# A change to a kernel

A Trainium2 kernel in Tile. Each change is traced through the code before it is run; then its result is given, and at the end why.

## The inputs

From the reference program:

~~~python
D_MODEL = 1024
BATCH = 1
SEQ = 256
DEPTH = 1
CHUNK = 64
D_CONV = D_MODEL
CONV_WIDTH = 31
D_SGU = D_MODEL
SGU_BLOCK = 128
SGU_GROUPS = 8
SGU_GROUP_DIM = D_SGU // SGU_GROUPS
D_IN = 2 * D_CONV + 2 * D_SGU + 2 * D_MODEL
SPLITS = (D_CONV, 2 * D_CONV, 2 * D_CONV + 2 * D_SGU, 2 * D_CONV + 2 * D_SGU + D_MODEL)
N_EXPERTS = 32
TOP_K = 4
D_EXPERT = D_MODEL
SWIGLU_LIMIT = 7.0
SWIGLU_ALPHA = 1.702
MOE_BLOCK = 128
LN_EPS = 1e-5
DEEPNORM_ALPHA = float((2 * DEPTH) ** 0.25)
DEEPNORM_BETA = float((8 * DEPTH) ** -0.25)
kernel_name = "hybrid_conv_sgu_moe_deepnorm_adaln"
_drawn_inputs = setup_inputs
def setup_inputs(seed: int = 0) -> dict:
    key = jax.random.key(seed)
    ks = jax.random.split(key, 32)
    L, D = DEPTH, D_MODEL
    return {
        "x": _normal(ks[0], (BATCH, SEQ, D), 1.0),
        "c": _normal(ks[1], (BATCH, D), 1.0),
        "w_mod": _normal(ks[2], (L, D, 6 * D), 0.5 * D ** -0.5),
        "b_mod": _normal(ks[3], (L, 6 * D), 0.02),
        "w_in": _normal(ks[4], (L, D, D_IN), D ** -0.5),
        "b_in": _normal(ks[5], (L, D_IN), 0.02),
        "conv_w": _normal(ks[6], (L, CONV_WIDTH, D_CONV), CONV_WIDTH ** -0.5),
        "conv_b": _normal(ks[7], (L, D_CONV), 0.02),
        "ln_a_g": 1.0 + _normal(ks[8], (L, D_CONV), 0.05),
        "ln_a_b": _normal(ks[9], (L, D_CONV), 0.02),
        "w_a": _normal(ks[10], (L, D_CONV, D), D_CONV ** -0.5),
        "b_a": _normal(ks[11], (L, D), 0.02),
        "ln_v_g": 1.0 + _normal(ks[12], (L, D_SGU), 0.05),
        "ln_v_b": _normal(ks[13], (L, D_SGU), 0.02),
        "w_s": _normal(ks[14], (L, SGU_GROUPS, SGU_BLOCK, SGU_BLOCK), SGU_BLOCK ** -0.5),
        "b_s": 1.0 + _normal(ks[15], (L, SGU_GROUPS, SGU_BLOCK), 0.1),
        "w_b": _normal(ks[16], (L, D_SGU, D), D_SGU ** -0.5),
        "b_b": _normal(ks[17], (L, D), 0.02),
        "w_out": _normal(ks[18], (L, D, D), DEEPNORM_BETA * D ** -0.5),
        "b_out": _normal(ks[19], (L, D), 0.02),
        "post1_g": 1.0 + _normal(ks[20], (L, D), 0.05),
        "post1_b": _normal(ks[21], (L, D), 0.02),
        "w_router": _normal(ks[22], (L, D, N_EXPERTS), D ** -0.5),
        "b_router": _normal(ks[23], (L, N_EXPERTS), 0.01),
        "w_gu": _normal(ks[24], (L, N_EXPERTS, D, 2 * D_EXPERT), D ** -0.5),
        "b_gu": _normal(ks[25], (L, N_EXPERTS, 2 * D_EXPERT), 0.02),
        "w_dn": _normal(ks[26], (L, N_EXPERTS, D_EXPERT, D), DEEPNORM_BETA * D_EXPERT ** -0.5),
        "b_dn": _normal(ks[27], (L, N_EXPERTS, D), 0.02),
        "post2_g": 1.0 + _normal(ks[28], (L, D), 0.05),
        "post2_b": _normal(ks[29], (L, D), 0.02),
    }
def setup_inputs(seed=0):
    import zlib
    import numpy as np
    out = dict(_drawn_inputs(seed))
    spreads = {}
    factors = {'b_mod': 4.417,
     'b_in': 8.0,
     'conv_b': 8.0,
     'ln_a_g': 24.209,
     'ln_a_b': 49.231,
     'b_a': 36.194,
     'ln_v_g': 25.128,
     'ln_v_b': 53.924,
     'b_s': 7.572,
     'b_b': 39.865,
     'b_out': 8.0,
     'b_router': 31.959,
     'b_gu': 26.384,
     'b_dn': 8.0,
     'post2_b': 2.931}
    for name, (base, spread) in spreads.items():
        noise = np.random.default_rng([zlib.crc32(name.encode()), seed]).standard_normal(out[name].shape)
        drawn = base * np.exp(spread * noise) if base else spread * noise
        out[name] = __import__('jax').numpy.asarray(drawn.astype(out[name].dtype))
    for name, factor in factors.items():
        out[name] = (out[name] * factor).astype(out[name].dtype)
    return out
~~~

## The kernel

This version passes the check below. Parts that the changes do not touch are left out, as marked.

~~~python
from contextlib import ExitStack
import concourse.bass as bass
import concourse.tile as tile
from concourse import mybir
from concourse.bass import ds
from concourse.masks import make_identity
from concourse._compat import with_exitstack
F32 = mybir.dt.float32
F32R = mybir.dt.float32r
I32 = mybir.dt.int32
U32 = mybir.dt.uint32
AF = mybir.ActivationFunctionType
# ... lines 13 to 15 left out
P = 128
T = 256
NT = 2
D = 1024
KC = 8
E = 32
# ... lines 22 to 25 left out
NSTATIC = 31
# ... lines 27 to 34 left out
NAT_V = (0, 2, 3)
NAT_U = (0, 2, 3)
NAT_G = (0, 2, 3)
NAT_B = ()
NAT_A = ()
NAT_O = ()
# ... lines 41 to 52 stand in the diff
    pe, ve, sc, gp, sp = nc.tensor, nc.vector, nc.scalar, nc.gpsimd, nc.sync
    const = ctx.enter_context(tc.tile_pool(name="const", bufs=1))
    rawp = ctx.enter_context(tc.tile_pool(name="rawp", bufs=N_RAW))
    hip = ctx.enter_context(tc.tile_pool(name="hip", bufs=N_HI))
    lop = ctx.enter_context(tc.tile_pool(name="lop", bufs=N_LO))
    a8 = ctx.enter_context(tc.tile_pool(name="a8", bufs=7))
    yap = ctx.enter_context(tc.tile_pool(name="yap", bufs=1))
    sm = ctx.enter_context(tc.tile_pool(name="sm", bufs=2))
# ... lines 61 to 63 left out
    rows = mix.enter_context(tc.tile_pool(name="rows", bufs=5))
    tmp = mix.enter_context(tc.tile_pool(name="tmpm", bufs=2))
    uid = [0]
    def nm(s):
        uid[0] += 1
        return f"{s}_{uid[0]}"
    def A8(shape, dt=F32, name="a8"):
        return a8.tile(shape, dt, name=nm(name), tag="a8")
    def BIG():
        return big.tile([P, D], F32, name=nm("big"), tag="big")
    def MS():
        return msp.tile([P, 512], F32, name=nm("ms"), tag="ms")
    def ROW(name, n=P):
        return rows.tile([n, D], F32, name=nm(name), tag="row")
    def f(t):
        return t.bitcast(F32)
    def split(src, hi, lo):
        sc.copy(hi, src)
        ve.tensor_tensor(lo, src, f(hi), op=ALU.subtract)
    def raw_tile():
        return rawp.tile([P, 2 * D], F32, name=nm("raw"), tag="raw")
    def bc_ap(ap, n):
        return bass.AP(tensor=ap.tensor, offset=ap.offset, ap=[[0, P], [1, n]])
    def bcast_pair(n0, n1, eng, t=None):
        t = A8([P, 2, D], name="pair") if t is None else t
        for i, n in enumerate((n0, n1)):
            eng.dma_start(t[:, i], bc_ap(a[n], D))
        return t
# ... lines 92 to 117 stand in the diff
        sp.dma_start(raw.rearrange("p (k c) -> p k c", k=2),
                     w[ci * 256:(ci + 1) * 256, c0:c0 + D].rearrange("(k p) c -> p k c", p=P))
        return raw
    seq = {}
    def push_block(key, w, c0, native):
        seq[key] = len(chunks)
        for ci in range(4):
            chunks.append(Chunk(lambda ci=ci: load_rows2(w, c0, ci), ci in native))
# ... lines 126 to 136 left out
    def expert_raw(j, i):
        if j < NSTATIC and i in XRAW and rawx:
            return rawx[0].tile([P, 2 * D], F32, name=nm("raw"), tag="rawx")
        return raw_tile()
    def load_gu(j, k):
        raw = expert_raw(j, k)
        if j == 0:
            src = a["w_gu"][0, 0, k * P:(k + 1) * P]
        else:
            src = a["w_gu"][0, ds(expert_reg(j), 1), k * P:(k + 1) * P].rearrange("o p c -> p (o c)")
        sp.dma_start(raw, src)
        return raw
    def load_dn(j, ci):
        raw = expert_raw(j, KC + ci)
        if j == 0:
            src = a["w_dn"][0, 0, ci * 256:(ci + 1) * 256].rearrange("(k p) c -> p k c", p=P)
        else:
            src = a["w_dn"][0, ds(expert_reg(j), 1), ci * 256:(ci + 1) * 256].rearrange("o (k p) c -> p (o k) c", p=P)
        sp.dma_start(raw.rearrange("p (k c) -> p k c", k=2), src)
        return raw
    def push_gu(j):
        seq["gu", j] = len(chunks)
        for k in range(KC):
            chunks.append(Chunk(lambda k=k: load_gu(j, k), k in NAT_E))
    def push_dn(j):
        seq["dn", j] = len(chunks)
        for ci in range(4):
            chunks.append(Chunk(lambda ci=ci: load_dn(j, ci), False))
# ... lines 165 to 171 left out
    ident = const.tile([P, P], F32, name="ident")
    make_identity(nc, ident)
    ones = const.tile([P, P], F32, name="ones")
    gp.memset(ones, 1.0)
    csil = tmp.tile([KC, P], F32, name="csil", tag="m2")
    sc.activation(csil, crow, AF.Silu)
    condT = const.tile([P, KC], F32, name="condT")
    pc = MS()
    pe.transpose(pc[:, :KC], csil, ident[:KC, :KC])
    ve.tensor_copy(condT, pc[:, :KC])
    def mod_chunk(part, k):
        raw = raw_tile()
        sp.dma_start(raw, a["w_mod"][0, k * P:(k + 1) * P, part * 2048:(part + 1) * 2048])
        return raw
    def mod_acc(part):
        acc = A8([P, 2048], name="macc")
        gp.memset(acc, 0.0)
        gp.dma_start(acc[0:1], a["b_mod"][0:1, part * 2048:(part + 1) * 2048])
        return acc
    def mod_add(acc, raw, k):
        ve.scalar_tensor_tensor(acc, raw, condT[:, k:k + 1], acc, op0=ALU.mult, op1=ALU.add)
# ... lines 193 to 196 left out
    prow = ROW("prow", NPAR)
# ... lines 198 to 205 left out
    gp.iota(jp, pattern=[[1, P]], base=0, channel_multiplier=-1, allow_small_or_imprecise_dtypes=True)
    iota_s = const.tile([P, P], F32, name="iota_s")
    gp.iota(iota_s, pattern=[[1, P]], base=1, channel_multiplier=0, allow_small_or_imprecise_dtypes=True)
    pio = const.tile([P, 1], F32, name="pio")
    gp.iota(pio, pattern=[[0, 1]], base=0, channel_multiplier=1, allow_small_or_imprecise_dtypes=True)
    eps = const.tile([P, 1], F32, name="eps")
    gp.memset(eps, LN_EPS)
# ... lines 213 to 215 left out
    gp.tensor_scalar(rep, rep, 0.0, None, op0=ALU.is_equal)
# ... lines 217 to 221 left out
    gp.tensor_scalar(triu, jp, 0.0, None, op0=ALU.is_ge)
    strict = const.tile([E, E], F32, name="strict")
    gp.tensor_scalar(strict, jp[:E, :E], 0.0, None, op0=ALU.is_gt)
    dshift = const.tile([P, P], F32, name="dshift")
    gp.tensor_tensor(dshift, jp, jp, op=ALU.mult)
    gp.tensor_scalar(dshift, dshift, 4096.0, None, op0=ALU.is_equal)
# ... lines 228 to 247 left out
        ve.tensor_scalar(dst, src, mu, rs, op0=ALU.subtract, op1=ALU.mult)
    def ln_affine(dst, src, g, b):
        mu, rs = ln_stats(src)
        ve.scalar_tensor_tensor(dst, src, mu, g, op0=ALU.subtract, op1=ALU.mult)
        ve.scalar_tensor_tensor(dst, dst, rs, b, op0=ALU.mult, op1=ALU.add)
    def ln_sum(dst, p_, scale, q_, junk):
        s1 = sm.tile([P, 1], F32, name=nm("s1"), tag="s1", bufs=4)
        ve.scalar_tensor_tensor(dst, p_, scale, q_, op0=ALU.mult, op1=ALU.add, accum_out=s1)
        ve.tensor_scalar(s1, s1, -1.0 / D, None, op0=ALU.mult)
        s2 = sm.tile([P, 1], F32, name=nm("s2"), tag="s2", bufs=4)
        sc.activation(junk, dst, AF.Square, bias=s1, scale=1.0, accum_out=s2)
        rs = sm.tile([P, 1], F32, name=nm("rs"), tag="rs")
        sc.activation(rs, s2, AF.Sqrt, bias=eps, scale=1.0 / D)
        ve.reciprocal(rs, rs)
        return s1, rs
    ps0, ps1 = BIG(), BIG()
    outs = [t_[:, n * 512:(n + 1) * 512] for t_ in (ps0, ps1) for n in range(2)]
    for k in range(KC):
        if k:
            raws.append(mod_chunk(0, k))
# ... lines 268 to 270 left out
        if k in MOD_DVE:
            mod_add(acc, raws[k], k)
            continue
        if k == KC - 1:
            for n in range(4):
                pe.matmul(outs[n], lhsT=ones, rhs=acc[:, n * 512:(n + 1) * 512], start=False, stop=False)
        for n in (2, 3, 0, 1):
            pe.matmul(outs[n], lhsT=condT[:, k:k + 1].to_broadcast([P, P]), rhs=raws[k][:, n * 512:(n + 1) * 512],
# ... lines 279 to 285 left out
    for kk in range(KC // 2):
        ps = MS()
        for i in range(2):
            k = kk * 2 + i
            for t in range(NT):
                pe.transpose(ps[:, i * T + t * P:i * T + (t + 1) * P], xs[:, t, k * P:(k + 1) * P], ident)
        k2s = slice(kk * 2, kk * 2 + 2)
        sc.copy(hT[:, k2s].rearrange("p k t -> p (k t)"), ps)
        split(hT[:, k2s], hT_hi[:, k2s], hT_lo[:, k2s])
    par = const.tile([P, KC, NPAR], F32, name="par")
    pt = MS()
    for k in range(KC):
        pe.transpose(pt[:, k * NPAR:(k + 1) * NPAR], prow[:, k * P:(k + 1) * P], ident[:NPAR, :NPAR])
    sc.copy(par, pt[:, :KC * NPAR].rearrange("p (k c) -> p k c", k=KC))
# ... lines 300 to 302 left out
    def bg_step(budget):
        while bgq and budget > 0:
            cost, fn = bgq.pop(0)
            fn()
            budget -= cost
    def gemm_T(base, af, ahi, alo):
        accs = [BIG(), BIG()]
        for ci in range(4):
            ck = chunk(base + ci)
            for k2 in range(2):
                k = 2 * ci + k2
                for n in range(KC):
# ... lines 315 to 318 left out
                    if ck.native:
                        pe.matmul(o, lhsT=ck.raw[:, k2 * D + n * P:k2 * D + (n + 1) * P], rhs=af[:, k], start=b0, stop=b1)
                    else:
                        pe.matmul(o, lhsT=ck.hi[k2][:, s], rhs=ahi[:, k], start=b0, stop=False)
                        pe.matmul(o, lhsT=ck.hi[k2][:, s], rhs=alo[:, k], start=False, stop=False)
                        pe.matmul(o, lhsT=ck.lo[k2][:, s], rhs=ahi[:, k], start=False, stop=b1)
            bg_step(6.4 if ck.native else 2.6)
        return [accs[n // 4][:, (n % 4) * T:(n % 4 + 1) * T] for n in range(KC)]
    def z_block(b):
        return gemm_T(seq["in", b], hT, hT_hi, hT_lo)
    g1, sh2, sc2 = ROW("g1"), ROW("sh2"), ROW("sc2")
    g2c = const.tile([P, D], F32, name="g2c")
# ... lines 331 to 335 left out
    def mod1_fin():
        for h, r in enumerate((g1, sh2)):
            for n in range(2):
                ps = MS()
                c = h * D + n * 512
                pe.matmul(ps, lhsT=ones, rhs=modst["a1"][:, c:c + 512], start=True, stop=True)
                sc.copy(r[:, n * 512:(n + 1) * 512], ps)
    def mod_row_half(q, ci):
        raw = raw_tile()
        sp.dma_start(raw.rearrange("p (k c) -> p k c", k=2),
                     a["w_mod"][0, ci * 256:(ci + 1) * 256, q * D:(q + 1) * D].rearrange("(k p) c -> p k c", p=P))
        return raw
    def mod_sc2_add(ci):
        if ci == 0:
            modst["a2"] = ROW("sacc")
            gp.memset(modst["a2"], 0.0)
            gp.dma_start(modst["a2"][0:1], a["b_mod"][0:1, 4 * D:5 * D])
        raw = mod_row_half(4, ci)
        for k2 in range(2):
            mod_add(modst["a2"], raw[:, k2 * D:(k2 + 1) * D], 2 * ci + k2)
    def mod_sc2_fin():
        for n in range(2):
# ... lines 358 to 377 stand in the diff
    for r in range(4):
        gp.dma_start(braw[r * E:(r + 1) * E], a["b_gu"][0, :, (r % 2) * D:(r % 2 + 1) * D])
    ve.tensor_scalar(braw, braw, hmask[:, 1:2], None, op0=ALU.add)
    bgu = const.tile([P, D], F32R, name="bgu")
    ve.tensor_copy(bgu, braw)
    ve.tensor_tensor(bgu[64:P], braw[64:P], f(bgu)[64:P], op=ALU.subtract)
    sg = A8([P, KC, T], name="sg")
    for n in range(KC):
        sc.activation(sg[:, n], z[n], AF.Sigmoid, bias=bcol(n, C_BIN + 1), scale=1.0)
# ... lines 387 to 399 left out
    for n in range(KC):
        for t0 in range(0, TAPS, 4):
            t1 = min(t0 + 4, TAPS)
            bgq.append((0.33 * (t1 - t0), lambda n=n, t0=t0, t1=t1: conv(n, t0, t1)))
    wsr = A8([P, KC, P], name="wsr")
    gp.dma_start(wsr, a["w_s"][0].rearrange("g i j -> i g j"))
    wsT = rows.tile([P, KC, P], F32, name="wsT", tag="row")
    for h in range(2):
        ps = MS()
        for g in range(4):
            pe.transpose(ps[:, g * P:(g + 1) * P], wsr[:, h * 4 + g], ident)
        sc.copy(wsT[:, h * 4:h * 4 + 4].rearrange("p g i -> p (g i)"), ps)
    gp.memset(wsT[64:P, :, 0:64], 0.0)
    bs = ROW("bs")
    gp.dma_start(bs, bc_ap(a["b_s"], D))
    for h in range(2):
        ps = MS()
        pe.matmul(ps, lhsT=ones, rhs=wsT[:, h * 4:h * 4 + 4].rearrange("p g i -> p (g i)"), start=True, stop=True)
# ... lines 418 to 423 left out
    for n in range(KC):
        sc.activation(vT[:, n], z[n], AF.Gelu, bias=bcol(n, C_BIN + 3), scale=1.0)
    vt = A8([P, NT, D], name="vt")
    for t in range(NT):
        for h in range(2):
            ps = MS()
            for i in range(4):
                k = h * 4 + i
                pe.transpose(ps[:, i * P:(i + 1) * P], vT[:, k, t * P:(t + 1) * P], ident)
            sc.copy(vt[:, t, h * 512:(h + 1) * 512], ps)
# ... lines 434 to 436 left out
    for n in range(KC):
        sc.activation(uT[:, n], z[n], AF.Gelu, bias=bcol(n, C_BIN + 2), scale=1.0)
    sb_hi = A8([P, KC, T], F32R, "sbhi")
    sb_lo = A8([P, KC, T], F32R, "sblo")
    for gg in range(KC // 2):
        ps = MS()
        m2 = tmp.tile([P, 512], F32, name=nm("m2"), tag="m2")
        for i in range(2):
# ... lines 445 to 448 left out
            bsb = bs[:, g * P:(g + 1) * P][:, None, :].to_broadcast([P, NT, P])
# ... lines 450 to 454 left out
        ve.tensor_tensor(u2, u2, m2, op=ALU.mult)
        split(uT[:, g2s], sb_hi[:, g2s], sb_lo[:, g2s])
    z = z_block(5)
    sgb = A8([P, KC, T], name="sgb")
    for n in range(KC):
        sc.activation(sgb[:, n], z[n], AF.Sigmoid, bias=bcol(n, C_BIN + 5), scale=1.0)
    z = z_block(4)
    sga = A8([P, KC, T], name="sga")
    for n in range(KC):
        sc.activation(sga[:, n], z[n], AF.Sigmoid, bias=bcol(n, C_BIN + 4), scale=1.0)
# ... lines 465 to 469 left out
    def lna_mean():
        pm = MS()
        for n in range(KC):
            pe.matmul(pm[:, :T], lhsT=onesD, rhs=cT[:, n], start=n == 0, stop=n == KC - 1)
        for h in range(2):
            hs = slice(h * 4, h * 4 + 4)
            ve.tensor_tensor(cT[:, hs], cT[:, hs], pm[:, None, :T].to_broadcast([P, 4, T]), op=ALU.subtract)
            sc.activation(sq[:, hs], cT[:, hs], AF.Square)
    def lna_var():
        pv = MS()
        for n in range(KC):
            pe.matmul(pv[:, :T], lhsT=onesD, rhs=sq[:, n], start=n == 0, stop=n == KC - 1)
        sc.activation(rstd, pv[:, :T], AF.Sqrt, bias=eps, scale=1.0)
        ve.reciprocal(rstd, rstd)
    def lna_out(h):
        hs = slice(h * 4, h * 4 + 4)
        ve.tensor_tensor(cT[:, hs], cT[:, hs], rstd[:, None, :].to_broadcast([P, 4, T]), op=ALU.mult)
        for n in range(h * 4, h * 4 + 4):
            sc.activation(cT[:, n], cT[:, n], AF.Silu, bias=bcol(n, C_LNAB), scale=bcol(n, C_LNAG))
        split(cT[:, hs], ca_hi[:, hs], ca_lo[:, hs])
    bgq += [(9.0, lna_mean), (9.0, lna_var), (9.0, lambda: lna_out(0)), (9.0, lambda: lna_out(1))]
    z = gemm_T(seq["b"], uT, sb_hi, sb_lo)
    bg_step(100.0)
# ... lines 493 to 498 stand in the diff
    for n in range(KC):
        ve.scalar_tensor_tensor(sga[:, n], z[n], bcol(n, C_BA), sga[:, n], op0=ALU.add, op1=ALU.mult)
        if n % 2:
            n2 = slice(n - 1, n + 1)
            ve.tensor_tensor(sga[:, n2], sga[:, n2], sgb[:, n2], op=ALU.add)
            split(sga[:, n2], m_hi[:, n2], m_lo[:, n2])
    bg_step(100.0)
    hold[0] = seq["gu", 0]
    h2 = A8([P, NT, D], name="h2")
    x1 = A8([P, NT, D], name="x1")
    modc = const.tile([P, 2, KC], F32, name="modc")
    br = const.tile([P, E], F32, name="br")
    prep = {}
    def prepare():
        bo = ROW("bo")
        gp.dma_start(bo, bc_ap(a["b_out"], D))
        gp.dma_start(x1, a["x"][0].rearrange("(t p) d -> p t d", p=P))
        prep["p1"] = bcast_pair("post1_g", "post1_b", gp)
        wr = rows.tile([P, KC, P], F32, name="wr", tag="row")
        gp.memset(wr, 0.0)
        gp.dma_start(wr[:, :, 0:E], a["w_router"][0].rearrange("(k p) e -> p k e", p=P))
        gp.dma_start(br, bc_ap(a["b_router"], E))
        prep["wr"] = wr
        ve.tensor_tensor(bo, bo, g1, op=ALU.mult)
        for t in range(NT):
            ve.scalar_tensor_tensor(x1[:, t], x1[:, t], ALPHA, bo, op0=ALU.mult, op1=ALU.add)
    def prepare_router():
        wr = prep["wr"]
        for i, r in enumerate((sc2, sh2)):
            for h in range(2):
                ps = MS()
                for q in range(4):
                    pe.transpose(ps[:, q * P:(q + 1) * P], r[:, (h * 4 + q) * P:(h * 4 + q + 1) * P], ident)
                sc.copy(modc[:, i, h * 4:h * 4 + 4], ps.rearrange("p (q s) -> p q s", q=4)[:, :, 0])
        ps = MS()
        for k in range(KC):
            pe.matmul(ps[:, 0:P], lhsT=modc[:, 1, k:k + 1].to_broadcast([P, P]), rhs=wr[:, k],
                      start=k == 0, stop=k == KC - 1)
# ... lines 537 to 544 stand in the diff
        for t in range(NT):
            ts_ = slice(t * P, (t + 1) * P)
            for ci, ck in cks:
                for k2 in range(2):
                    k = 2 * ci + k2
                    for n in range(2):
# ... lines 551 to 553 left out
                        if ck.native:
                            pe.matmul(o, lhsT=sga[:, k, ts_], rhs=ck.raw[:, k2 * D + n * 512:k2 * D + (n + 1) * 512],
                                      start=b0, stop=b1)
                        else:
                            pe.matmul(o, lhsT=m_hi[:, k, ts_], rhs=ck.hi[k2][:, s], start=b0, stop=False)
                            pe.matmul(o, lhsT=m_lo[:, k, ts_], rhs=ck.hi[k2][:, s], start=False, stop=False)
# ... lines 560 to 567 stand in the diff
    def g2_step(n):
        while g2q and n > 0:
            g2q.pop(0)()
            n -= 1
    ctx.enter_context(tc.manual_schedule(engines={ET.DVE}))
    chain = ExitStack()
    chain.enter_context(tc.manual_schedule(engines=CHAIN))
    h2_hi = A8([P, NT, D], F32R, "h2hi")
    h2_lo = A8([P, NT, D], F32R, "h2lo")
    hn = A8([P, NT, D], name="hn")
    h2T = A8([P, KC, T], name="h2T")
    mask = const.tile([P, NT, E], F32, name="mask")
    comb = const.tile([P, NT, E], F32, name="comb")
    L = [dict() for t in range(NT)]
    def small(name, n=1, dt=F32, **kw):
        return sm.tile([P, n], dt, name=nm(name), tag=name, **kw)
    def c_mul(t):
        ve.tensor_tensor(h2[:, t], yo[t], g1, op=ALU.mult)
    def c_add(t, s):
        s1 = L[t]["s", s] = small("s1", bufs=4)
        if s == 0:
            ve.scalar_tensor_tensor(x1[:, t], h2[:, t], 1.0, x1[:, t], op0=ALU.mult, op1=ALU.add, accum_out=s1)
        else:
            ve.scalar_tensor_tensor(x1[:, t], x1[:, t], L[t]["r", 0], p1[:, 1], op0=ALU.mult, op1=ALU.add, accum_out=s1)
        ve.tensor_scalar(s1, s1, -1.0 / D, None, op0=ALU.mult)
        s2 = small("s2", bufs=4)
        sc.activation(h2[:, t], x1[:, t], AF.Square, bias=s1, scale=1.0, accum_out=s2)
        rs = L[t]["r", s] = small("crs", bufs=4)
        sc.activation(rs, s2, AF.Sqrt, bias=eps, scale=1.0 / D)
    def c_rec(t, s):
        ve.reciprocal(L[t]["r", s], L[t]["r", s])
    def c_gain(t):
        ve.scalar_tensor_tensor(x1[:, t], x1[:, t], L[t]["s", 0], p1[:, 0], op0=ALU.add, op1=ALU.mult)
    def c_norm(t):
        ve.tensor_scalar(hn[:, t], x1[:, t], L[t]["s", 1], L[t]["r", 1], op0=ALU.add, op1=ALU.mult)
    def c_transpose(t):
        for h in range(2):
            ps = MS()
            for q in range(4):
                k = h * 4 + q
                pe.transpose(ps[:, q * P:(q + 1) * P], hn[:, t, k * P:(k + 1) * P], ident)
            L[t]["T", h] = ps
    def c_copies(t):
        for h in range(2):
            sc.copy(h2T[:, h * 4:h * 4 + 4, t * P:(t + 1) * P], L[t]["T", h].rearrange("p (q s) -> p q s", q=4))
    def c_router(t):
# ... lines 614 to 622 stand in the diff
        ve.tensor_tensor(h2_lo[:, t, ns], h2[:, t, ns], f(h2_hi)[:, t, ns], op=ALU.subtract)
    def c_top(t):
        lg = L[t]["lg"] = small("lg", E)
        ve.tensor_tensor(lg, pl[:, t * P:t * P + E], br, op=ALU.add)
        v8 = L[t]["v8"] = small("v8", 8)
        ve.max(v8, lg)
        i8 = small("i8", 8, U32)
        ve.max_index(i8, v8, lg)
        i8f = small("i8f", 8)
        ve.tensor_scalar(i8f, i8, 1.0, None, op0=ALU.add)
        ve.tensor_scalar(mask[:, t], iota_s[:, :E], i8f[:, 0:1], None, op0=ALU.is_equal)
        for q in range(1, TOPK):
            ve.scalar_tensor_tensor(mask[:, t], iota_s[:, :E], i8f[:, q:q + 1], mask[:, t], op0=ALU.is_equal, op1=ALU.add)
    def c_exp(t):
        ng = small("ng")
        ve.tensor_scalar(ng, L[t]["v8"][:, 0:1], -1.0, None, op0=ALU.mult)
        ex = L[t]["ex"] = small("ex", E)
        sc.activation(ex, L[t]["lg"], AF.Exp, bias=ng, scale=1.0)
    def c_comb(t):
        su, ex = small("su"), L[t]["ex"]
        ve.scalar_tensor_tensor(ex, ex, 1.0, mask[:, t], op0=ALU.mult, op1=ALU.mult, accum_out=su)
# ... lines 644 to 678 stand in the diff
        pe.matmul(pcn[:E, 0:P], lhsT=mask[:, t], rhs=ones, start=t == 0, stop=t == NT - 1)
    pr = MS()
    pe.matmul(pr[:, 0:E], lhsT=triu, rhs=mask[:, 0], start=True, stop=True)
# ... lines 682 to 687 stand in the diff
    nj = const.tile([E, 1], F32, name="nj")
    ve.tensor_scalar(nj, cnt, 0.0, e0, op0=ALU.is_gt, op1=ALU.max)
    ve.scalar_tensor_tensor(nj, cnt, float(P), nj, op0=ALU.is_gt, op1=ALU.add)
    pst = MS()
# ... lines 692 to 701 stand in the diff
    ve.tensor_tensor(endj, start, nj, op=ALU.add)
    J = const.tile([E, P], F32, name="J")
    gp.memset(J, 0.0)
    JR = const.tile([E, NJOB], F32R, name="JR")
    ge = sm.tile([E, NJOB], F32, name="ge", tag="ge")
    ve.tensor_scalar(ge, iota_j, start, None, op0=ALU.is_ge)
    rhs = const.tile([E, P], F32, name="jrhs")
    gp.memset(rhs, 0.0)
    bas = sm.tile([E, NJOB], F32, name="bas", tag="ge")
    ve.tensor_scalar(bas, iota_j, start, float(P), op0=ALU.subtract, op1=ALU.mult)
    ve.scalar_tensor_tensor(J[:, :NJOB], iota_j, endj, ge, op0=ALU.is_lt, op1=ALU.mult)
    ncn = sm.tile([E, NJOB], F32, name="ncn", tag="ge")
    ve.tensor_scalar(ncn, bas, cnt, -1.0, op0=ALU.subtract, op1=ALU.mult)
    ve.tensor_tensor(rhs[:, 0:NJOB], bas, J[:, :NJOB], op=ALU.mult)
    ve.tensor_tensor(rhs[:, NJOB:2 * NJOB], ncn, J[:, :NJOB], op=ALU.mult)
    ve.tensor_scalar(rhs[:, 2 * NJOB:3 * NJOB], J[:, :NJOB], pio[:E], None, op0=ALU.mult)
    ve.tensor_copy(rhs[:, 3 * NJOB:3 * NJOB + 1], nj)
    pb = MS()
    pe.matmul(pb[:, 0:P], lhsT=ones[:E, :], rhs=rhs, start=True, stop=True)
# ... lines 721 to 726 stand in the diff
    bc = const.tile([P, P], F32, name="bc")
    ve.tensor_copy(bc, pb[:, 0:P])
    base_b = bc[:, 0:NJOB]
    fA = const.tile([P, NJOB], F32, name="fA")
    ve.tensor_scalar(fA, bc[:, NJOB:2 * NJOB], 64.0, None, op0=ALU.is_gt)
    P1 = const.tile([P, NT, NJOB], F32, name="P1")
    PL = const.tile([P, NT, NJOB], F32, name="PL")
    offl = sm.tile([P, NJOB], F32, name="offl", tag="off")
    ve.tensor_scalar(offl, fA, 3936.0, 64.0, op0=ALU.mult, op1=ALU.add)
# ... lines 736 to 743 stand in the diff
    def one_hots(p, eng):
        js = [j for j in (2 * p, 2 * p + 1) if j < NMAX]
        oh = tmp.tile([P, NT, 2 * P], F32R, name=nm("oh"), tag="oh", bufs=2)
        ol = tmp.tile([P, NT, 2 * P], F32R, name=nm("ol"), tag="ol", bufs=1)
        for t in range(NT):
            for i, j in enumerate(js):
                eng.tensor_scalar(oh[:, t, i * P:(i + 1) * P], iota_s, P1[:, t, j:j + 1], None, op0=ALU.is_equal)
# ... lines 751 to 772 stand in the diff
    tgtA = const.tile([P, NJOB], F32, name="tgtA")
# ... lines 774 to 780 stand in the diff
    def mm512(outs, lhsT, w, start=False, stop=False):
        for n, o in enumerate(outs):
            pe.matmul(o, lhsT=lhsT, rhs=w[:, n * 512:(n + 1) * 512], start=start, stop=stop)
    def halves(t_):
        return [t_[:, n * 512:(n + 1) * 512] for n in range(2)]
    def gather(p):
# ... lines 787 to 789 left out
        for i, j in enumerate(js):
            sel = tmp.tile([P, 2, 2, 64], F32R, name=nm("sel"), tag="sel", bufs=3)
            gp.tensor_copy(sel, JQ[:, j, :, :, None].to_broadcast([P, 2, 2, 64]))
            st[j].update(S=S, i=i, oh=oh, sel=sel.rearrange("p h a s -> p h (a s)"))
        def unit(kk):
            box = []
            def mm():
                box.append(MS())
                for i in range(2):
                    k = kk * 2 + i
                    for q, (hs, o_) in enumerate(((h2_hi, oh), (h2_lo, ol))):
# ... lines 801 to 803 left out
            return [mm, lambda: sc.copy(S[:, kk * 2:kk * 2 + 2].rearrange("p k i s -> p (k i s)"), box[0])]
        return [unit(kk) for kk in range(KC // 2)]
    def gather_lo(p):
# ... lines 807 to 813 left out
        with tc.If(rv > 0):
            for kk in range(KC // 2):
                ps = MS()
# ... lines 817 to 821 left out
                sc.copy(S3[:, kk * 2:kk * 2 + 2].rearrange("p k i s -> p (k i s)"), ps)
    def slot_weights(j, target):
        box = []
        def mm():
            box.append(MS())
            pe.matmul(box[0][:, 0:T], lhsT=JR[:, j:j + 1].to_broadcast([E, P]), rhs=posT, start=True, stop=True)
            pe.matmul(box[0][:, T:2 * T], lhsT=J[:, j:j + 1].to_broadcast([E, P]), rhs=combT, start=True, stop=True)
        def out_():
            if "ohT" not in st[j]:
                st[j]["ohT"] = tmp.tile([P, T], F32, name=nm("ohT"), tag="ohT", bufs=3)
            ohT = st[j]["ohT"]
            sc.mul(ohT, box[0][:, T:2 * T], 1.0 / SW_A)
            ve.scalar_tensor_tensor(ohT, box[0][:, 0:T], target[:, j:j + 1], ohT, op0=ALU.is_equal, op1=ALU.mult)
        return [mm, out_]
    def gate_up_out(s):
        if "g" not in s:
            s["g"] = yap.tile([P, 2 * D], F32, name=nm("g"), tag="ya")
        for n in range(2):
            sc.copy(s["g"][:, n * D:(n + 1) * D], s["ps"][n])
    waiting, active = [], []
    def tick():
        for u_ in active:
            u_.pop(0)()
        active[:] = [u_ for u_ in active if u_]
    def begin():
        if waiting and not active:
            u_ = waiting.pop(0)
            u_.pop(0)()
            if u_:
                active.append(u_)
    def flush():
        while waiting or active:
            tick()
            begin()
    def flush_active():
        while active:
            tick()
    def run_gu(j):
        s = st[j]
        s["ps"] = [BIG(), BIG()]
# ... lines 862 to 864 left out
        for k in range(KC):
            ck = chunk(seq["gu", j] + k)
            tick()
            todo.append((k, ck))
            for h in range(2):
                if ck.native:
                    mm512(outs[h], f(S)[:, k, i], ck.raw[:, h * D:(h + 1) * D], start=k == 0)
                else:
                    mm512(outs[h], S[:, k, i], ck.hi[h], start=k == 0)
            if not ck.native:
# ... lines 875 to 881 stand in the diff
                    for h in range(2):
                        if ck.native:
                            mm512(outs[h], f(s["S3"])[:, kk, i], ck.raw[:, h * D:(h + 1) * D])
                        else:
                            mm512(outs[h], s["S3"][:, kk, i], ck.hi[h])
# ... lines 887 to 889 left out
        active.append([lambda: gate_up_out(s)])
    def swiglu_in(pss, x):
        r = slice(x * 64, x * 64 + 64)
        gt = tmp.tile([P, 4, 64], F32, name=nm("gt"), tag="gt", bufs=2)
        ut = tmp.tile([P, 4, 64], F32, name=nm("ut"), tag="ut", bufs=1)
        ve.tensor_scalar(gt, pss[0][:, :, r], 7.0, None, op0=ALU.min)
        sc.activation(gt, gt, AF.Silu, scale=SW_A)
        ve.tensor_scalar(ut, pss[1][:, :, r], 8.0, -6.0, op0=ALU.min, op1=ALU.max)
        return gt, ut
    def swiglu_out(dst, gu):
        dst = gu[0] if dst is None else dst
        ve.tensor_tensor(dst, gu[1], gu[0], op=ALU.mult)
        return dst
    def to_channels(g, rhs_, hh):
        pss = []
        for part in range(2):
            ps = MS()
# ... lines 907 to 909 left out
            pss.append(ps.rearrange("p (c s) -> p c s", c=4))
        return pss
    def fold_units(j):
        s = st[j]
        def unit(hh):
            c4 = slice(hh * 4, hh * 4 + 4)
            box = []
            def mm():
                if hh == 0:
                    s["Sd"] = A8([P, 2, KC, P], F32R, "Sd")
                    s["fold"] = fold = tmp.tile([P, P], F32, name=nm("fold"), tag="fold")
                    gp.tensor_scalar(fold, dshift, fB[:, j:j + 1], None, op0=ALU.mult)
                    gp.tensor_tensor(fold, fold, ident, op=ALU.add)
                box.append(to_channels(s["g"], s["fold"], hh))
            def act1():
                box.append(swiglu_in(box[0], 0))
            def act2():
                Sd = s["Sd"]
                act = swiglu_out(None, box[1])
                sc.copy(Sd[:, 0, c4, 0:64], act)
                ve.tensor_tensor(Sd[:, 0, c4, 64:P], act, f(Sd)[:, 0, c4, 0:64], op=ALU.subtract)
                with tc.If(s["av"] > 0):
                    act = swiglu_out(None, swiglu_in(box[0], 1))
                    sc.copy(Sd[:, 1, c4, 0:64], f(Sd)[:, 0, c4, 64:P])
                    sc.copy(Sd[:, 0, c4, 64:P], act)
                    ve.tensor_tensor(Sd[:, 1, c4, 64:P], act, f(Sd)[:, 0, c4, 64:P], op=ALU.subtract)
            return [mm, act1, act2]
        return [unit(hh) for hh in range(2)]
    def run_dn(j):
        s = st[j]
        pd = BIG()
# ... lines 941 to 943 left out
        for ci in range(4):
            ck = chunk(seq["dn", j] + ci)
            tick()
            for h in range(2):
                k = 2 * ci + h
                todo.append((k, ck.hi[h]))
                mm512(outs, Sd[:, 0, k], ck.hi[h], start=k == 0)
# ... lines 951 to 957 stand in the diff
                    mm512(outs, Sd[:, 1, k], hi)
            todo = []
        mm512(outs, Sd[:, 0, KC - 1], ck.lo[1], stop=True)
        active.append([lambda: dn_out(s, pd)])
    def dn_out(s, pd):
        if "ob" not in s:
            s["ob"] = tmp.tile([P, D], F32, name=nm("ob"), tag="ob", bufs=2)
        ve.tensor_tensor(s["ob"], pd, g2c, op=ALU.mult)
    bstf = const.tile([P, NT, 2, 6], F32, name="bstf")
    def scatter_units(js):
        fin = js[0] >= NSTATIC - 1
        def unit(t, n):
            yy = y[:, t, n * 512:(n + 1) * 512]
            box = []
            def add():
                ve.tensor_tensor(yy, yy, box[0], op=ALU.add)
                if fin:
                    ve.bn_stats(bstf[:, t, n], yy)
            def mm():
                box.append(MS())
                for i, j in enumerate(js):
# ... lines 979 to 982 left out
    def start_units():
        def unit(t, n):
            box = []
            def mm():
                box.append(MS())
                pe.matmul(box[0], lhsT=combT[:, t * P:(t + 1) * P], rhs=bdn[:, n * 512:(n + 1) * 512],
                          start=True, stop=True)
            ns = slice(n * 512, (n + 1) * 512)
            def out_():
                ve.tensor_tensor(y[:, t, ns], box[0], g2c[:, ns], op=ALU.mult)
                ve.scalar_tensor_tensor(y[:, t, ns], x1[:, t, ns], ALPHA, y[:, t, ns], op0=ALU.mult, op1=ALU.add)
            return [mm, out_]
        return [unit(t, n) for t in range(NT) for n in range(2)]
    def flags(j):
        fl = ints[0:1, NJOB + 1 + j:NJOB + 2 + j]
# ... lines 998 to 1005 stand in the diff
        flags(j)
        waiting += fold_units(j - 1) if j else start_units()
        if j % 2 == 1 and j + 1 < NSTATIC:
            waiting += gather((j + 1) // 2)
        if j % 2 == 0 and j:
            waiting += scatter_units(unsc)
            unsc = []
        if j:
            waiting.append(slot_weights(j - 1, tgt))
        run_gu(j)
        if j == 0:
            flush()
# ... lines 1018 to 1021 left out
        if j == last:
            flush()
            waiting += fold_units(last)
        run_dn(j - 1)
        unsc.append(j - 1)
# ... lines 1027 to 1031 left out
    flush()
# ... lines 1033 to 1039 left out
    def tail_job(j):
# ... lines 1041 to 1046 left out
        for kk in range(KC // 2):
            ps = MS()
            for i in range(2):
                k = kk * 2 + i
                for q, hs in enumerate((h2_hi, h2_lo)):
# ... lines 1052 to 1054 left out
            sc.copy(S[:, kk * 2:kk * 2 + 2].rearrange("p k s -> p (k s)"), ps)
        s["ps"] = [BIG(), BIG()]
        outs = [halves(t_) for t_ in s["ps"]]
        for k in range(KC):
            raw = load_gu(j, k)
            for h in range(2):
                mm512(outs[h], S[:, k, 0:P], raw[:, h * D:(h + 1) * D], start=k == 0)
        gp.tensor_copy(sel, JQ[:, j, :, 0:1, None].to_broadcast([P, 2, 2, 64]))
# ... lines 1063 to 1065 left out
        for hh in range(2):
            pss = to_channels(s["g"], ident, hh)
            for x in range(2):
                swiglu_out(aT[:, hh * 4:hh * 4 + 4, x * 64:x * 64 + 64], swiglu_in(pss, x))
        pd = BIG()
        for ci in range(4):
            raw = load_dn(j, ci)
            for k2 in range(2):
                k = ci * 2 + k2
                mm512(halves(pd), aT[:, k], raw[:, k2 * D:(k2 + 1) * D], start=k == 0, stop=k == KC - 1)
        dn_out(s, pd)
        waiting.append(slot_weights(j, tgtA))
        waiting.extend(scatter_units([j]))
        flush()
# ... lines 1080 to 1084 left out
    for t in range(NT):
        mv = sm.tile([P, 2], F32, name=nm("mv"), tag="mv")
        ve.bn_aggr(mv, bstf[:, t])
        rs = sm.tile([P, 1], F32, name=nm("rs"), tag="rs")
        sc.activation(rs, mv[:, 1:2], AF.Sqrt, bias=eps, scale=1.0)
        ve.reciprocal(rs, rs)
        ve.scalar_tensor_tensor(y[:, t], y[:, t], mv[:, 0:1], p2[:, 0], op0=ALU.subtract, op1=ALU.mult)
# ... lines 1092 to 1095 left out
_INS = ["x", "c", "w_mod", "b_mod", "w_in", "b_in", "conv_w", "conv_b", "ln_a_g", "ln_a_b", "w_a", "b_a",
        "ln_v_g", "ln_v_b", "w_s", "b_s", "w_b", "b_b", "w_out", "b_out", "post1_g", "post1_b",
        "w_router", "b_router", "w_gu", "b_gu", "w_dn", "b_dn", "post2_g", "post2_b"]
# ... lines 1099 to 1114 left out
~~~

## The check

Each version is built for the chip and then run in the instruction-level simulator with its race detector on. The run must end, and the outputs must be finite and agree with the reference within bounds. A version can fail by a data race, a semaphore race, a deadlock, NaN or inf, wrong values, a read of memory that it has not written, or a refusal by the build. The simulator fills memory that was never written with NaN and refuses most reads of bytes that still belong to an earlier tile. Tile gives a tile its slot at its first write; tiles of one tag take their slots in the order in which the code first writes them, while other ready work may be reordered; a deadlock over slots is found when the kernel is built.

## Change 1, to the kernel above

~~~diff
--- before.py
+++ after.py
@@ -41,12 +41,15 @@
 NAT_E = ()
 AHEAD = 2
 XRAW = ()
-MOD_DVE = (1, 3)
-NSPL = 2
-N_RAW, N_HI, N_LO = 5, 9, 5
-N_EARLY = 1
+MOD_DVE = (1, 3, 5)
+N_RAW, N_HI, N_LO = 5, 12, 5
+N_EARLY = 2
+G_GU = (1, 3, 5, 7)
+G_DN = (1, 3)
 CHAIN = {ET.PE, ET.Activation}
 H2_POOL = True
+G2_EARLY = 1
+G2 = (5, 1, 1, 1, 1, 1, 1)
 @with_exitstack
 def kernel_body(ctx, tc, a, out):
     nc = tc.nc
@@ -92,26 +95,28 @@
     class Chunk:
         def __init__(self, load, native):
             self.load, self.native = load, native
-            self.raw = self.hi = self.lo = None
+            self.raw, self.hi, self.lo = None, [], []
     chunks = []
     issued = [0]
     hold = [None]
+    def split_half(c, later=False):
+        q = len(c.hi)
+        c.hi.append(hip.tile([P, D], F32R, name=nm("hi"), tag="hi"))
+        c.lo.append(lop.tile([P, D], F32R, name=nm("lo"), tag="lo"))
+        src = c.raw[:, q * D:(q + 1) * D]
+        sc.copy(c.hi[q], src)
+        low = lambda: ve.tensor_tensor(c.lo[q], src, f(c.hi[q]), op=ALU.subtract)
+        if later:
+            return low
+        low()
     def chunk(i):
         while issued[0] <= min(i + AHEAD, len(chunks) - 1) and issued[0] != hold[0]:
             c = chunks[issued[0]]
             issued[0] += 1
             if c.raw is None:
                 c.raw = c.load()
-            if not c.native:
-                c.hi, c.lo = [], []
-                for q in range(NSPL):
-                    n = 2 * D // NSPL
-                    hi = hip.tile([P, n], F32R, name=nm("hi"), tag="hi")
-                    lo = lop.tile([P, n], F32R, name=nm("lo"), tag="lo")
-                    split(c.raw[:, q * n:(q + 1) * n], hi, lo)
-                    for o in range(0, n, D):
-                        c.hi.append(hi[:, o:o + D])
-                        c.lo.append(lo[:, o:o + D])
+            while not c.native and len(c.hi) < 2:
+                split_half(c)
         return chunks[i]
     def load_rows2(w, c0, ci):
         raw = raw_tile()
@@ -358,20 +363,22 @@
             ps = MS()
             pe.matmul(ps, lhsT=ones, rhs=modst["a2"][:, n * 512:(n + 1) * 512], start=True, stop=True)
             sc.activation(sc2[:, n * 512:(n + 1) * 512], ps, AF.Identity, bias=ones[:, 0:1], scale=1.0)
-    def mod_g2_steps():
+    def mod_g2(c0, c1):
         pg = BIG()
-        b2 = ROW("bg2", 1)
-        gp.dma_start(b2, a["b_mod"][0:1, 5 * D:6 * D])
-        raws_ = [mod_row_half(5, ci) for ci in range(4)]
-        def step(k, n):
-            pe.matmul(pg[:, n * 512:(n + 1) * 512], lhsT=condT[:, k:k + 1].to_broadcast([P, P]),
-                      rhs=raws_[k // 2][:, (k % 2) * D + n * 512:(k % 2) * D + (n + 1) * 512], start=k == 0, stop=False)
-        def fin():
-            for n in range(2):
-                pe.matmul(pg[:, n * 512:(n + 1) * 512], lhsT=ones[0:1, :], rhs=b2[:, n * 512:(n + 1) * 512],
-                          start=False, stop=True)
-            sc.copy(g2c, pg)
-        return [lambda k=k, n=n: step(k, n) for k in range(KC) for n in range(2)] + [fin]
+        steps = []
+        if c0 == 0:
+            b2 = ROW("bg2", 1)
+            gp.dma_start(b2, a["b_mod"][0:1, 5 * D:6 * D])
+            steps += [(ones[0:1, :], b2[:, n * 512:(n + 1) * 512], n) for n in range(2)]
+        for ci in range(c0, c1):
+            raw = mod_row_half(5, ci)
+            for k2 in range(2):
+                k = 2 * ci + k2
+                steps += [(condT[:, k:k + 1].to_broadcast([P, P]), raw[:, k2 * D + n * 512:k2 * D + (n + 1) * 512], n)
+                          for n in range(2)]
+        def step(i, lhsT, w, n):
+            pe.matmul(pg[:, n * 512:(n + 1) * 512], lhsT=lhsT, rhs=w, start=i < 2, stop=i >= len(steps) - 2)
+        return [lambda i=i, s=s: step(i, *s) for i, s in enumerate(steps)], pg
     bgq += [(2.26, lambda k=k: mod1_add(k)) for k in range(KC)] + [(0.0, mod1_fin)]
     z = z_block(1)
     braw = ROW("braw")
@@ -493,6 +500,10 @@
     bgq += [(2.3, lambda ci=ci: mod_sc2_add(ci)) for ci in range(4)] + [(0.0, mod_sc2_fin)]
     for n in range(KC):
         ve.scalar_tensor_tensor(sgb[:, n], z[n], bcol(n, C_BB), sgb[:, n], op0=ALU.add, op1=ALU.mult)
+    q, pg = mod_g2(0, G2_EARLY)
+    for fn in q:
+        fn()
+    sc.copy(g2c, pg)
     z = gemm_T(seq["a"], cT, ca_hi, ca_lo)
     m_hi = A8([P, KC, T], F32R, "mhi")
     m_lo = A8([P, KC, T], F32R, "mlo")
@@ -537,8 +548,6 @@
         ve.tensor_tensor(br, br, ps[:, 0:E], op=ALU.add)
         for k in range(KC):
             sc.mul(wr[:, k, 0:E], wr[:, k, 0:E], modc[:, 0, k:k + 1])
-        warm = sm.tile([P, 1], F32, name="warm", tag="warm")
-        sc.activation(warm, eps, AF.Sqrt)
     yo = [BIG(), BIG()]
     for c2 in range(2):
         cks = [(ci, chunk(seq["out"] + ci)) for ci in (2 * c2, 2 * c2 + 1)]
@@ -560,8 +569,8 @@
                             pe.matmul(o, lhsT=m_hi[:, k, ts_], rhs=ck.lo[k2][:, s], start=False, stop=b1)
             if c2 == 0:
                 prepare() if t == 0 else prepare_router()
-    g2q = mod_g2_steps()
-    loads = [chunks[i] for i in range(hold[0], hold[0] + N_EARLY)]
+    g2q, pg2 = mod_g2(G2_EARLY, 4)
+    loads = chunks[hold[0]:hold[0] + N_EARLY]
     for c in loads:
         c.raw = c.load()
     p1, wr = prep["p1"], prep["wr"]
@@ -614,9 +623,9 @@
         ts_ = slice(t * P, (t + 1) * P)
         for k in range(KC):
             pe.matmul(pl[:, ts_], lhsT=h2T[:, k, ts_], rhs=wr[:, k], start=k == 0, stop=k == KC - 1)
-    def c_h2(t, eng):
-        eng.tensor_tensor(h2[:, t], hn[:, t], sc2, op=ALU.mult)
-        eng.tensor_tensor(h2[:, t], h2[:, t], sh2, op=ALU.add)
+    def c_h2(t, eng0, eng1):
+        eng0.tensor_tensor(h2[:, t], hn[:, t], sc2, op=ALU.mult)
+        eng1.tensor_tensor(h2[:, t], h2[:, t], sh2, op=ALU.add)
         sc.copy(h2_hi[:, t], h2[:, t])
     def c_lo(t, n=None):
         ns = slice(0, D) if n is None else slice(n * 512, (n + 1) * 512)
@@ -644,35 +653,42 @@
         ve.reciprocal(su, su)
         ve.tensor_scalar(comb[:, t], ex, su, None, op0=ALU.mult)
     h2_eng = gp if H2_POOL else ve
+    warm = small("warm")
+    sc.activation(warm, wr[:, KC - 1, 0:1], AF.Sqrt, bias=eps, scale=0.0)
+    lows = [split_half(loads[0], True) for q in range(2)]
     c_mul(0)
     c_add(0, 0)
+    lows[0]()
     c_gain(0)
-    g2_step(4)
+    c_mul(1)
+    pl = BIG()
     c_rec(0, 0)
     c_add(0, 1)
-    c_mul(1)
-    pl = BIG()
+    c_add(1, 0)
+    g2_step(G2[0])
     c_rec(0, 1)
     c_norm(0)
-    c_add(1, 0)
     c_transpose(0)
     c_copies(0)
+    g2_step(G2[1])
     c_gain(1)
+    c_rec(1, 0)
     c_router(0)
-    c_rec(1, 0)
+    g2_step(G2[2])
     c_add(1, 1)
-    g2_step(2)
-    c_h2(0, h2_eng)
-    c_top(0)
+    lows[1]()
     c_rec(1, 1)
     c_norm(1)
+    c_h2(0, gp, gp)
+    c_top(0)
+    c_lo(0, 0)
     c_transpose(1)
     c_copies(1)
+    g2_step(G2[3])
     c_router(1)
-    c_lo(0)
-    c_h2(1, h2_eng)
+    c_h2(1, gp, ve)
     c_exp(0)
-    g2_step(1)
+    g2_step(G2[4])
     c_top(1)
     pcn = MS()
     for t in range(NT):
@@ -682,6 +698,8 @@
     pe.matmul(pr[:, E:2 * E], lhsT=triu, rhs=mask[:, 1], start=True, stop=False)
     pe.matmul(pr[:, E:2 * E], lhsT=ones, rhs=mask[:, 0], start=False, stop=True)
     c_exp(1)
+    lows = [split_half(loads[1], True) for q in range(2)]
+    g2_step(G2[5])
     c_lo(1, 0)
     cnt = const.tile([E, 1], F32, name="cnt")
     ve.tensor_copy(cnt, pcn[:E, 0:1])
@@ -692,10 +710,11 @@
     pe.matmul(pst[:E, 0:P], lhsT=strict, rhs=nj.to_broadcast([E, P]), start=True, stop=True)
     pos = const.tile([P, NT, E], F32, name="pos")
     ve.scalar_tensor_tensor(pos, pr[:, 0:2 * E].rearrange("p (t e) -> p t e", t=NT), OFF, mask, op0=ALU.add, op1=ALU.mult)
-    c_comb(0)
+    c_lo(1, 1)
     pp = MS()
     for t in range(NT):
         pe.transpose(pp[:E, t * P:(t + 1) * P], pos[:, t], ident)
+    g2_step(G2[6])
     start = const.tile([E, 1], F32, name="start")
     ve.tensor_copy(start, pst[:E, 0:1])
     endj = const.tile([E, 1], F32, name="endj")
@@ -721,6 +740,7 @@
     posT = const.tile([E, T], F32R, name="posT")
     combT = const.tile([E, T], F32, name="combT")
     ve.tensor_copy(posT, pp[:E, 0:T])
+    c_lo(0, 1)
     pj = BIG()
     for t in range(NT):
         pe.matmul(pj[:, t * P:(t + 1) * P], lhsT=f(posT)[:, t * P:(t + 1) * P], rhs=J, start=True, stop=True)
@@ -736,8 +756,6 @@
     for t in range(NT):
         ve.scalar_tensor_tensor(P1[:, t], pj[:, t * P:t * P + NJOB], -OFF, base_b, op0=ALU.add, op1=ALU.subtract)
         ve.tensor_tensor(PL[:, t], P1[:, t], offl, op=ALU.add)
-    c_lo(1, 1)
-    c_comb(1)
     g2_step(100)
     mix.close()
     tmp = ctx.enter_context(tc.tile_pool(name="tmp", bufs=2))
@@ -751,22 +769,20 @@
                 eng.tensor_scalar(ol[:, t, i * P:(i + 1) * P], iota_s, PL[:, t, j:j + 1], None, op0=ALU.is_equal)
         return oh, ol
     first = one_hots(0, ve)
+    for low in lows:
+        low()
+    c_comb(0)
+    c_comb(1)
     ints = const.tile([1, 2 * NJOB + 1 + NJOB // 2], I32, name="ints")
     ve.tensor_copy(ints[:, 0:NJOB + 1], bc[0:1, 2 * NJOB:3 * NJOB + 1])
     ve.tensor_copy(ints[:, NJOB + 1:2 * NJOB + 1], fA[0:1])
     ve.tensor_tensor(ints[:, 2 * NJOB + 1:2 * NJOB + 1 + NJOB // 2], fA[0:1, 0:NJOB:2], fA[0:1, 1:NJOB:2], op=ALU.add)
-    hold[0] = None
-    chunk(seq["gu", 0] - AHEAD + 1)
-    pq = MS()
+    pq = BIG()
     pe.matmul(pq[:, 0:P], lhsT=rep, rhs=J, start=True, stop=True)
     JQ = const.tile([P, NJOB, 2, 2], F32, name="JQ")
     for h in range(2):
         ve.tensor_scalar(JQ[:, :, h, 0], pq[:, 0:NJOB], hmask[:, h:h + 1], None, op0=ALU.mult)
         ve.tensor_tensor(JQ[:, :, h, 1], JQ[:, :, h, 0], fA, op=ALU.mult)
-    pt = MS()
-    for t in range(NT):
-        pe.transpose(pt[:E, t * P:(t + 1) * P], comb[:, t], ident)
-    ve.tensor_copy(combT, pt[:E, 0:T])
     ve.tensor_copy(JR, J[:, :NJOB])
     fB = const.tile([P, NJOB], F32, name="fB")
     ve.tensor_scalar(fB, bc[:, NJOB:2 * NJOB], 64.0, None, op0=ALU.is_le)
@@ -774,7 +790,6 @@
     ve.tensor_scalar(tgtA, base_b, pio1, None, op0=ALU.add)
     tgt = const.tile([P, NJOB], F32, name="tgt")
     ve.scalar_tensor_tensor(tgt, fB, hi64, tgtA, op0=ALU.mult, op1=ALU.add)
-    chain.close()
     bdn = A8([E, D], name="bdn")
     gp.dma_start(bdn, a["b_dn"][0])
     y = A8([P, NT, D], name="y")
@@ -875,7 +890,7 @@
                 for h in range(2):
                     mm512(outs[h], S[:, k, i], ck.lo[h])
             begin()
-            if k % 2 == 0:
+            if k not in G_GU:
                 continue
             with tc.If(s["a"] > 0):
                 for kk, ck in todo:
@@ -951,7 +966,7 @@
                 if k < KC - 1:
                     mm512(outs, Sd[:, 0, k], ck.lo[h])
             begin()
-            if ci % 2 == 0:
+            if ci not in G_DN:
                 continue
             with tc.If(s["a"] > 0):
                 for k, hi in todo:
@@ -998,8 +1013,17 @@
         st[j]["a"] = pe.value_load(fl, min_val=0, max_val=1)
         st[j]["av"] = nc.values_load(fl, engines=(ET.DVE, ET.Activation), min_val=0, max_val=1)
     waiting += gather(0)
-    flush()
+    for i in range(2):
+        begin()
+        tick()
     gather_lo(0)
+    ve.tensor_tensor(g2c, g2c, pg2, op=ALU.add)
+    hold[0] = None
+    for t in range(NT):
+        pe.transpose(pq[:E, T + t * P:T + (t + 1) * P], comb[:, t], ident)
+    ve.tensor_copy(combT, pq[:E, T:2 * T])
+    chunk(seq["gu", 0] - AHEAD + 1)
+    chain.close()
     unsc = []
     last = NSTATIC - 1
     for j in range(NSTATIC):
~~~

### Trace

1. The diff, in order.
 - Constants: `MOD_DVE` gains 5. `N_HI` goes from 9 to 12, tag "hi". `N_EARLY` is 2. `G_GU`, `G_DN`, `G2_EARLY` and `G2` are new, and `NSPL` goes.
 - `split_half` makes one hi and one lo tile per half, with an optional late DVE subtract.
 - `mod_g2(c0, c1)` replaces `mod_g2_steps`. It uses one BIG, row "bg2" and raw tiles. An early part is copied to `g2c`, and `pg2` is added later.
 - The old warm activation is removed. A new one reads `wr` with `scale=0.0`.
 - `c_h2` takes two engines. The chain is reordered around `lows`, `c_lo`, `c_comb` and `g2_step`.
 - `pq` becomes a BIG. The `comb` transposes move into `pq[:E, T:2*T]`.
 - `chain.close()`, `hold[0] = None` and the early `chunk` call move after `gather_lo(0)`. `flush()` becomes two begin/tick pairs.

2. Do the accumulation flags in `mod_g2` hold? For (0, 1) the list has 2 bias steps and 4 weight steps. Steps 0 and 1 start banks n=0 and n=1, and steps 4 and 5 stop them. For (1, 4) there are 3*2*2 = 12 steps. Steps 0 and 1 (k=2) start, and 10 and 11 stop. `start=i < 2` sets one start per bank, which is what the Trainium skill's PSUM page requires of a group's first matmul. `G2` issues 5+6 = 11 steps and `g2_step(100)` issues the twelfth. The bias lies only in the first part, and `ve.tensor_tensor(g2c, g2c, pg2, op=ALU.add)` sums k=0..1 with k=2..7. It has one PSUM input and precedes `start_units` and `dn_out`. The values are complete.

3. Are raw slots enough? `mod_g2(1, 4)` takes 3 and `loads` takes 2, so 5 of 5. The next raw is chunk gu0+2 in `run_gu(0)`. By then all 12 g2 steps are issued, so a g2 raw can be released. No wait is circular.

4. Are loaded chunks split twice or left unsplit? `lows = [split_half(loads[0], True) ...]` makes q=0 and q=1, with q fixed by each call. `loads[1]` follows. When `chunk(gu0-1)` reaches gu0 and gu0+1, `len(c.hi) < 2` is false. Each lo gets its write from `lows[0]()`, `lows[1]()` or the later loop, all before `run_gu(0)`. Four lo tiles fit 5 slots.

5. Do the BIG tiles chain into a deadlock? First-write order is `yo[0]`, `yo[1]`, `pg2` (at `g2_step(5)`), `pl`, `pj`, `pq`. If the unseen count is three, `pl` needs `yo[0]`, freed by `c_mul(0)`. `pj` needs `yo[1]`, freed by `c_mul(1)`. `pq` needs `pl`, freed by `c_top(1)`. All these reads stand earlier on DVE. `run_gu(0)` then needs two, and `pj`, `pg2` and `pq` have had their last reads. For MS with two slots: pst after the `cnt` copy, pp after `pos`, pb after `start`. No cycle shows. The pool counts are not printed.

6. Does sharing `pq` corrupt `JQ`? The transposes write columns 256 to 511 and `JQ` reads from column 0. They lie in one 2 KiB bank. A transpose clears bits, not data, and Tile serializes two engines on one bank within a tensor.

7. Chain order for t=1: `c_mul(1)`, `c_add(1,0)`, `c_gain(1)`, `c_rec(1,0)`, `c_add(1,1)`, `c_rec(1,1)`, `c_norm(1)`. Each reads what earlier calls wrote. The s1 tag has 4 buffers for 4 tiles. `c_h2(0)` precedes `c_lo(0,0)` and `c_lo(0,1)`. `c_h2(1)` precedes `c_lo(1,0)` and `c_lo(1,1)`. Both `c_comb` calls precede the `comb` transposes. The new warm reads `wr`, which is memset and then loaded. With finite weights it gives sqrt(eps), and nobody reads the result.

8. Is S read before it is written, now that `flush()` is gone? Two begin/tick pairs finish kk=0 and kk=1, so k=0..3. In `run_gu(0)`, `begin()` at k=0 issues the mm for kk=2, and `tick()` at k=1 copies it. kk=3 is copied at k=2. The reads of k=4 and k=6 come later in program order. `G_GU` and `G_DN` select the same odd indices as before. Closed.

9. Does the row tag still fit? At the early `mod_g2` the live rows are g1, sh2, bg2 and later sacc and sc2, five of five. bg2's readers are the immediate matmuls. No blocked order.

10. Space grows by 3 * 4096 = 12288 B per partition, so a sum is due. The SBUF page of the Trainium skill gives about 208 KiB usable. Pools open to the end:
 - raw 5*8192 = 40960
 - hi 12*4096 = 49152
 - lo 5*4096 = 20480
 - a8 7*8192 = 57344
 - yap 8192, by its printed `g` tile

 Together these are 176128 B.

11. The pool `tmp`, opened after `mix.close()`, printed tags only: oh 2*2048, ol 2048, sel 3*1024, ohT 3*1024, gt 2*1024, ut 1024, fold 2*512, ob 2*4096. That is 24576 B, and the total is 200704 B. At most about 12,100 B remain for `const` and `sm`.

12. Printed `const` tiles: g2c 4096, bgu 4096; ident, ones, iota_s, dshift, J, jrhs and bc 7*512 = 3584; posT and combT 2048; mask, comb and pos 768. That is 14592 B, giving 215296 B, already about 2,500 B over. A tile on E partitions still reserves its bytes on all 128. Not yet counted are par, P1, PL, JQ, ints, strict, triu, the small tiles and all of `sm`, several KiB more. The estimate is near 218 KiB.

13. Does this count contradict the passing kernel? With 9 hi slots the same listing is 12288 B less, 203008 B, and the uncounted several KiB still fit under about 208 KiB. The count is therefore consistent with the passing version. No line in the diff frees SBUF: `NSPL = 2` already meant [P, 1024] tiles, and rows, a8 and raw keep their counts. The mix phase ends before `tmp` opens, so its rows do not enter this sum. Whether an unprinted line shrinks the DMA scratch cannot be seen.

14. Weighing: ordering, slots, accumulation flags and first writes all close on printed lines. The partial flush is the riskiest new access, and the ticks at k=1 and k=2 close it. The remaining fault is capacity: the printed tiles alone pass the documented limit once the hi pool has 12 slots, on every schedule and at build time. The forecast is a refusal for lack of space, with doubt left by the unseen scratch setting.

Verdict before the run: the build refuses it (chance of passing: 42 in 100).

### Result

The version was refused by the build.

~~~text
ValueError: Not enough space for pool "rows" with 20 kb per partition, max_allocated=0 in MemoryType.SB. There was 12.3125 kb per partition left
  Pool allocated at kernel.py:67
  line 1136, in kernel: kernel_body(tc, args, o)
~~~

## Trying a fix

Steps 10 to 13 found it: `N_HI` at 12 adds 12 KiB. The message puts it at "rows", asking 20 kb with 12.3125 left. Ten slots would leave 20.3125, too little for "rows" plus 4 of `tmpm`, or 24 of `tmp`; nine leave 24.3125, enough for each.

~~~diff
--- before.py
+++ after.py
@@ -43,5 +43,5 @@
 XRAW = ()
 MOD_DVE = (1, 3, 5)
-N_RAW, N_HI, N_LO = 5, 12, 5
+N_RAW, N_HI, N_LO = 5, 9, 5
 N_EARLY = 2
 G_GU = (1, 3, 5, 7)
~~~

Nine hi slots give back 12 KiB, which leaves 0.3125 kb beside either set of later pools. The two early chunks hold four hi tiles. In `run_gu` the blocks at odd k release two chunks before chunk k+4 needs their slots, as before the change. Remaining risk lies in what the refusal hid: the moved `chain.close()`, with `gather_lo(0)` and its `tc.If` now inside the chain, and the BIG and MS orders, whose counts are not printed. Chance of passing: 79 in 100.

The patched version passed the check.

The run confirms that nine "hi" slots let every pool fit and that nothing hidden behind the refusal fails the check; the patched version was not run on a chip. The patch cures the fault and gives up only the three added slots. The 0.3125 kb counts printed tags alone. "before chunk k+4 needs their slots" is late: with nine slots chunk k+3 already needs one of them.

## Why change 1 failed

The rule comes from the message: a pool must fit in what the pools already placed leave. Every tile of "hi" is `[P, D]` F32R, 4096 B per partition, so a slot more costs that much in every phase. Before the change a margin of at most 320 B protected the unchanged `rows` and `tmpm`.

On a chip. The build refuses this version, so no program exists and nothing reaches a chip.

The trace in hindsight. Steps 10 to 12 decided it, and their sums hold for the printed tiles. The pool refused was `rows`, in the mix phase, which step 13 set aside. The two phases tie on printed tags: 20480 + 4096 = 24576 B, equal to the `tmp` sum. If the limit is about 212,800 B, the message implies at least about 224,800 B needed, about 219.5 KiB against the estimate "near 218 KiB", and about 24,100 B for `const`, `sm` and any unprinted pool or tile. The message states neither the limit nor the scratch size. The patched version's pass bears out the orders of steps 3 to 8 as far as one run of the check can, with nine slots; the PSUM pool counts in step 5 stay unseen.

To carry over. When a change raises a pool's `bufs`, multiply the added slots by slot bytes and test the total in every phase, including pools such as `rows` and `tmpm` that are open only for a while.
